# A change to a kernel

A Trainium2 kernel in Tile. Each change is traced through the code before it is run; then its result is given, and at the end why.

## The inputs

From the reference program:

~~~python
D_MODEL = 1024
BATCH = 1
SEQ = 128
DEPTH = 2
DEC_BATCH = 1
DEC_SEQ = 256
PAST_LEN = 128
GRID_W = 64
MIX_WIDTH = D_MODEL
A_WIDTH = MIX_WIDTH // 2
A_HEADS = 4
A_V_DIM = A_WIDTH // A_HEADS
A_QK_DIM = A_V_DIM // 2
B_WIDTH = MIX_WIDTH // 4
C_WIDTH = MIX_WIDTH - A_WIDTH - B_WIDTH
C_GROUPS = 4
C_GROUP_DIM = C_WIDTH // C_GROUPS
CHUNK = 128
CONV_W = 3
D_FF = 4 * D_MODEL
Q_BLOCK = 128
ROPE_BASE = 10000.0
ROPE_AXIS_DIM = A_QK_DIM // 2
IN_WIDTH = 3 * A_WIDTH + 3 * B_WIDTH + 2 * C_WIDTH
EPS = 1e-6
kernel_name = 'hybrid_diffattn_conv_chunkmlp_prefix_dit'
_drawn_inputs = setup_inputs
def setup_inputs(seed: int = 0) -> dict:
    key = jax.random.key(seed)
    ks = jax.random.split(key, 24)
    n = lambda k, s, sc: jax.random.normal(k, s, jnp.float32) * sc
    return {
        'x_prompt': n(ks[0], (BATCH, SEQ, D_MODEL), 1.0),
        'x_sample': n(ks[1], (DEC_BATCH, DEC_SEQ, D_MODEL), 1.0),
        'cache_k': n(ks[2], (DEC_BATCH, DEPTH, PAST_LEN, A_HEADS, 2 * A_QK_DIM), 1.0),
        'cache_v': n(ks[3], (DEC_BATCH, DEPTH, PAST_LEN, A_HEADS, A_V_DIM), 1.0),
        'c': n(ks[4], (DEC_BATCH, D_MODEL), 1.0),
        'c_ctx': n(ks[5], (D_MODEL,), 1.0),
        'w_mod': n(ks[6], (DEPTH, D_MODEL, 6 * D_MODEL), 0.5 * D_MODEL ** -0.5),
        'b_mod': n(ks[7], (DEPTH, 6 * D_MODEL), 0.02),
        'norm_mix': 1.0 + n(ks[8], (DEPTH, D_MODEL), 0.02),
        'norm_mlp': 1.0 + n(ks[9], (DEPTH, D_MODEL), 0.02),
        'w_in': n(ks[10], (DEPTH, D_MODEL, IN_WIDTH), D_MODEL ** -0.5),
        'lam_q1': n(ks[11], (DEPTH, A_QK_DIM), 0.1),
        'lam_k1': n(ks[12], (DEPTH, A_QK_DIM), 0.1),
        'lam_q2': n(ks[13], (DEPTH, A_QK_DIM), 0.1),
        'lam_k2': n(ks[14], (DEPTH, A_QK_DIM), 0.1),
        'subln': 1.0 + n(ks[15], (DEPTH, A_V_DIM), 0.02),
        'conv_w': n(ks[16], (DEPTH, CONV_W, B_WIDTH), CONV_W ** -0.5),
        'conv_b': n(ks[17], (DEPTH, B_WIDTH), 0.02),
        'w_s': n(ks[18], (DEPTH, C_GROUPS, CHUNK, CHUNK), CHUNK ** -0.5),
        'b_s': 1.0 + n(ks[19], (DEPTH, C_GROUPS, CHUNK), 0.02),
        'w_out': n(ks[20], (DEPTH, MIX_WIDTH, D_MODEL), MIX_WIDTH ** -0.5),
        'w_up': n(ks[21], (DEPTH, D_MODEL, D_FF), D_MODEL ** -0.5),
        'w_down': n(ks[22], (DEPTH, D_FF, D_MODEL), D_FF ** -0.5),
        'norm_final': 1.0 + n(ks[23], (D_MODEL,), 0.02),
    }
def setup_inputs(seed=0):
    import zlib
    import numpy as np
    out = dict(_drawn_inputs(seed))
    spreads = {}
    factors = {'norm_mix': 2.843,
     'norm_mlp': 4.576,
     'lam_q1': 6.32,
     'lam_k1': 6.1,
     'lam_q2': 7.442,
     'lam_k2': 8.0,
     'subln': 64.0,
     'conv_b': 24.869,
     'b_s': 25.344,
     'norm_final': 8.447,
     'cache_k': 8.0,
     'cache_v': 8.0}
    for name, (base, spread) in spreads.items():
        noise = np.random.default_rng([zlib.crc32(name.encode()), seed]).standard_normal(out[name].shape)
        drawn = base * np.exp(spread * noise) if base else spread * noise
        out[name] = __import__('jax').numpy.asarray(drawn.astype(out[name].dtype))
    for name, factor in factors.items():
        out[name] = (out[name] * factor).astype(out[name].dtype)
    return out
~~~

## The kernel

This version passes the check below.

~~~python
import heapq
import math
from contextlib import ExitStack
import concourse.bass as bass
import concourse.tile as tile
from concourse import mybir
from concourse._compat import with_exitstack
F32 = mybir.dt.float32
F32R = mybir.dt.float32r
AF = mybir.ActivationFunctionType
ALU = mybir.AluOpType
AX = mybir.AxisListType
P = 128
DM = 1024
KT = DM // P
DEPTH = 2
TP = 128
TS = 256
T = TP + TS
NH = 4
GRID_W = 64
EPS = 1e-6
FT = 4 * DM // P
HALF = FT // 2
GROUPS = ((0, 0, TP), (1, TP, T))
S_BMOD, S_NMIX, S_NMLP, S_SUBLN, S_CW, S_CB = 0, 48, 56, 64, 65, 71
S_LAYER = 73
S_FINAL = DEPTH * S_LAYER
S_ALL = S_FINAL + KT
Q0, K0, V0, GB0, GC0, XI0, U0, VS0 = 0, 512, 1024, 1536, 1792, 2048, 2304, 2560
TE = T + 2
@with_exitstack
def dit_kernel(ctx, tc, xT, cT, wmod, wmodT, wall, ck, cv, ws, lam, bs_in, small, rope, ident_in, yT, kT_out, v_out):
    nc = tc.nc
    const = ctx.enter_context(tc.tile_pool(name="const", bufs=1))
    wpool = ctx.enter_context(tc.tile_pool(name="wpool", bufs=1))
    work = ctx.enter_context(tc.tile_pool(name="work", bufs=2))
    ps = ctx.enter_context(tc.tile_pool(name="ps", bufs=1, space=bass.MemoryType.PSUM))
    ctx.enter_context(tc.manual_schedule(engines={mybir.EngineType.PE}))
    mm = nc.tensor.matmul
    c_sb = const.tile([P, KT, 2], F32, name="c_sb")
    nc.sync.dma_start(c_sb, cT)
    ident = const.tile([P, P], F32, name="ident")
    nc.scalar.dma_start(ident, ident_in)
    x = const.tile([P, KT, T], F32, name="x")
    sm = const.tile([P, S_ALL], F32, name="sm")
    nc.scalar.dma_start(sm, small)
    bs = const.tile([P, DEPTH, 2, P], F32, name="bs")
    rp = const.tile([P, 2, TS], F32, name="rp")
    ones_d = const.tile([P, P], F32, name="ones_d")
    nc.vector.memset(ones_d, 1.0 / DM)
    eps_t = const.tile([P, 1], F32, name="eps_t")
    nc.vector.memset(eps_t, EPS)
    nc.scalar.preload_act_table_set("natural_log_exp_and_others")
    sct = const.tile([P, KT, 32], F32, name="sct")
    nc.vector.memset(sct, 0.0)
    se = const.tile([P, KT, 2], F32, name="se")
    nc.scalar.activation(se, c_sb, AF.Exp, scale=-1.0)
    nc.vector.tensor_scalar_add(se, se, 1.0)
    nc.vector.reciprocal(se, se)
    nc.vector.tensor_mul(sct[:, :, 0:2], c_sb, se)
    state = {"chunk": 0}
    def raw_chunk(src):
        r = wpool.tile([P, 1024], F32, tag="raw", name="raw", bufs=6)
        nc.sync.dma_start(r, src)
        return r
    def chunk(r=None):
        i = state["chunk"]
        state["chunk"] = i + 1
        if r is None:
            r = raw_chunk(wall[i])
        else:
            nc.sync.dma_start(r, wall[i])
        hi = wpool.tile([P, 1024], F32R, tag="whi", name="whi", bufs=4)
        nc.scalar.copy(hi, r)
        lo = wpool.tile([P, 1024], F32R, tag="wlo", name="wlo", bufs=4)
        nc.vector.tensor_sub(lo, r, hi.bitcast(F32))
        return hi, lo
    queue = []
    clock = [0, 0]
    def start(gen, delay):
        clock[1] += 1
        heapq.heappush(queue, (clock[0] + delay, clock[1], gen))
    def step():
        _, _, gen = heapq.heappop(queue)
        wait = next(gen, None)
        if wait is not None:
            start(gen, wait)
    def tick(n=1):
        for _ in range(n):
            clock[0] += 1
            while queue and queue[0][0] <= clock[0]:
                step()
    def drain():
        while queue:
            clock[0] = max(clock[0], queue[0][0])
            step()
    def acc_tile(name="acc"):
        return ps.tile([P, 512], F32, tag="acc", name=name, bufs=4)
    def misc_tile(name="misc"):
        return ps.tile([P, 512], F32, tag="misc", name=name, bufs=3)
    def mm3(out, w, a, wsl, asl, first, last):
        (wh, wl), (ah, al) = w, a
        mm(out, wh[wsl], ah[asl], start=first, stop=False)
        mm(out, wh[wsl], al[asl], start=False, stop=False)
        mm(out, wl[wsl], ah[asl], start=False, stop=last)
    modv = [const.tile([P, 6, KT, 2], F32, name=f"modv{d}") for d in range(DEPTH)]
    amix = [const.tile([P, KT, 2], F32, name=f"amix{d}") for d in range(DEPTH)]
    amlp = [const.tile([P, KT, 2], F32, name=f"amlp{d}") for d in range(DEPTH)]
    def mod_done(d, v, base):
        o = d * S_LAYER + S_BMOD + v * KT
        nc.vector.tensor_add(modv[d][:, v], base, sm[:, o : o + KT].unsqueeze(2).to_broadcast([P, KT, 2]))
        if v in (1, 4):
            o = d * S_LAYER + (S_NMIX if v == 1 else S_NMLP)
            nc.vector.scalar_tensor_tensor(
                (amix if v == 1 else amlp)[d],
                modv[d][:, v],
                1.0,
                sm[:, o : o + KT].unsqueeze(2).to_broadcast([P, KT, 2]),
                ALU.add,
                ALU.mult,
            )
    wait = [2]
    def mod_products():
        for i, (d, v) in enumerate(MOD_PE):
            pm = ps.tile([P, 256], F32, tag="mod", name="pm", bufs=1)
            for kt in range(KT):
                w = raw_chunk(wmod[i, kt])
                for j in range(4):
                    mm(
                        pm[32 * j : 32 * j + 32, :],
                        sct[:, kt, :],
                        w[:, 256 * j : 256 * j + 256],
                        start=(kt == 0),
                        stop=(kt == KT - 1),
                    )
                if kt < KT - 1:
                    yield wait[0]
            tr = work.tile([P, KT, 32], F32, name="tr", tag="rtmp", bufs=1)
            nc.vector.transpose(tr.rearrange("p a b -> p (a b)"), pm)
            mod_done(d, v, tr[:, :, 0:2])
            if i < len(MOD_PE) - 1:
                yield wait[0]
    cb = const.tile([P, 2, DM], F32, name="cb")
    def spread_silu():
        for g in range(2):
            for half in range(2):
                dg = work.tile([P, 4, P], F32, name="dg", tag="e")
                for i in range(4):
                    nc.vector.tensor_scalar_mul(dg[:, i], ident, sct[:, 4 * half + i, g : g + 1])
                pb = acc_tile("pb")
                mm(pb, ones_d, dg.rearrange("p a b -> p (a b)"), start=True, stop=True)
                nc.scalar.mul(cb[:, g, 512 * half : 512 * half + 512], pb, float(DM))
    def mod_sums():
        for i, (d, v) in enumerate(MOD_DVE):
            mr = work.tile([P, KT, 2], F32, name="mr", bufs=2)
            for dt in range(KT):
                w = raw_chunk(wmodT[i, dt])
                for g in range(2):
                    junk = work.tile([P, DM], mybir.dt.bfloat16, name="junk", tag="rope", bufs=1)
                    nc.vector.scalar_tensor_tensor(
                        junk, w, 1.0, cb[:, g], ALU.mult, ALU.mult, accum_out=mr[:, dt, g : g + 1]
                    )
                if dt < KT - 1:
                    yield
            mod_done(d, v, mr)
            yield
    products = mod_products()
    sums = mod_sums()
    def until(steps, n):
        for i in range(n):
            r = next(steps)
            if i < n - 1:
                yield r
    def advance(steps, n=1):
        for _ in range(n):
            next(steps, None)
    stat = {}
    def stat_tile(dt, end=False):
        sq = work.tile([P, T], F32, name="sq", tag="tA", bufs=4)
        nc.scalar.activation(sq, x[:, dt, :], AF.Square)
        if dt == 0:
            stat["sq0"] = sq
        elif dt == 1:
            stat["acc"] = work.tile([P, T], F32, name="sacc", bufs=1)
            nc.vector.scalar_tensor_tensor(stat["acc"], stat["sq0"], 8.0 * EPS, sq, ALU.add, ALU.add)
        elif dt < KT - 1:
            nc.gpsimd.tensor_add(stat["acc"], stat["acc"], sq)
        elif end:
            stat["last"] = sq
        else:
            nc.vector.tensor_add(stat["acc"], stat["acc"], sq)
    def rsqrt_refined(y, a, ms):
        nc.vector.tensor_mul(a, y, y)
        nc.vector.scalar_tensor_tensor(a, a, -0.5, ms, ALU.mult, ALU.mult)
        nc.vector.scalar_tensor_tensor(y, a, 1.5, y, ALU.add, ALU.mult)
    def rstd_of_x(end=False):
        pm = misc_tile("pstat")
        mm(pm[:, 0:T], ones_d, stat["acc"], start=True, stop=not end)
        if end:
            mm(pm[:, 0:T], ones_d, stat["last"], start=False, stop=True)
        y = work.tile([P, T], F32, name="rstd", bufs=1)
        a = work.tile([P, T], F32, name="rtmp", tag="rtmp", bufs=1)
        nc.scalar.activation(y, pm[:, 0:T], AF.Ln)
        nc.scalar.activation(y, y, AF.Exp, scale=-0.5)
        rsqrt_refined(y, a, pm[:, 0:T])
        return y
    hh = const.tile([P, KT, TE], F32R, name="hh")
    hl = const.tile([P, KT, TE], F32R, name="hl")
    def normed(dt, rstd, scale, shift):
        t = work.tile([P, T], F32, name="t", tag="tA", bufs=4)
        for g, a, b in GROUPS:
            nc.vector.scalar_tensor_tensor(
                t[:, a:b], x[:, dt, a:b], scale[:, dt, g : g + 1], rstd[:, a:b], ALU.mult, ALU.mult
            )
        for g, a, b in GROUPS:
            nc.scalar.activation(hh[:, dt, a:b], t[:, a:b], AF.Identity, bias=shift[:, dt, g : g + 1])
        for g, a, b in GROUPS:
            nc.vector.scalar_tensor_tensor(
                hl[:, dt, a:b], t[:, a:b], shift[:, dt, g : g + 1], hh[:, dt, a:b].bitcast(F32),
                ALU.add, ALU.subtract,
            )
    def scaled(dt, scale):
        for g, a, b in GROUPS:
            nc.scalar.activation(hh[:, dt, a:b], x[:, dt, a:b], AF.Identity, scale=scale[:, dt, g : g + 1])
        for g, a, b in GROUPS:
            nc.vector.scalar_tensor_tensor(
                hl[:, dt, a:b], x[:, dt, a:b], scale[:, dt, g : g + 1], hh[:, dt, a:b].bitcast(F32),
                ALU.mult, ALU.subtract,
            )
    def shift_columns(shift):
        nc.scalar.copy(hh[:, :, T:TE], shift)
        nc.vector.tensor_sub(hl[:, :, T:TE], shift, hh[:, :, T:TE].bitcast(F32))
    def residual(dt, pacc, gate):
        for g, a, b in GROUPS:
            nc.vector.scalar_tensor_tensor(
                x[:, dt, a:b], pacc[:, a:b], gate[:, dt, g : g + 1], x[:, dt, a:b], ALU.mult, ALU.add
            )
    def proj_tiles(a, n=1, cols=T, name="acc", w=None):
        w = w or [chunk() for _ in range(n)]
        pt = [acc_tile(name) for _ in range(n)]
        for kt in range(KT):
            for i in range(n):
                mm3(pt[i][:, 0:cols], w[i], a, (slice(None), slice(kt * P, kt * P + P)),
                    (slice(None), kt, slice(0, cols)), kt == 0, kt == KT - 1)
                tick()
        return pt
    def proj_tokens(a, width, ws=()):
        out = [acc_tile("nat") for _ in range(T // P)]
        per = 1024 // width
        for c in range(KT // per):
            wh, wl = ws[c] if c < len(ws) else chunk()
            for i in range(per):
                kt = c * per + i
                cols = slice(i * width, i * width + width)
                for tt in range(T // P):
                    ah = a[0][:, kt, tt * P : tt * P + P]
                    al = a[1][:, kt, tt * P : tt * P + P]
                    o = out[tt][:, 0:width]
                    mm(o, ah, wh[:, cols], start=(kt == 0), stop=False)
                    mm(o, ah, wl[:, cols], start=False, stop=False)
                    mm(o, al, wh[:, cols], start=False, stop=(kt == KT - 1))
                    if width == 512 or tt < 2:
                        tick(1 if tt < 2 else 2)
        return out
    zp = [const.tile([P, T + 3], F32, name=f"zp{i}") for i in range(2)]
    for z in zp:
        nc.gpsimd.memset(z, 0.0)
    ZSEG = ((0, TP, 1), (TP, T, 2))
    KSEG = ((0, 0, TP, 0), (1, TP, T, 2 * TP))
    neg_lam = const.tile([P, DEPTH], F32, name="neg_lam")
    subg = const.tile([P, DEPTH], F32, name="subg")
    def lambdas(d):
        li = 0.8 - 0.6 * math.exp(-0.3 * d)
        lv = work.tile([P, 4, 64], F32, name="lv", tag="e")
        nc.sync.dma_start(lv, lam[d])
        pr = work.tile([P, 2, 64], F32, name="lpr", bufs=1)
        nc.vector.tensor_mul(pr, lv[:, 0::2, :], lv[:, 1::2, :])
        s2 = work.tile([P, 2], F32, name="ls", bufs=1)
        nc.vector.reduce_sum(s2, pr, axis=AX.X)
        nc.scalar.activation(s2, s2, AF.Exp)
        nc.vector.tensor_sub(neg_lam[:, d : d + 1], s2[:, 1:2], s2[:, 0:1])
        nc.vector.tensor_scalar_add(neg_lam[:, d : d + 1], neg_lam[:, d : d + 1], -li)
        s = d * S_LAYER + S_SUBLN
        nc.vector.tensor_scalar_mul(subg[:, d : d + 1], sm[:, s : s + 1], 1.0 - li)
    def shift_products(raws, shift, bias):
        sh = const.tile([P, KT, 32], F32, name="sh")
        nc.vector.memset(sh, 0.0)
        nc.vector.tensor_copy(sh[:, :, 0:2], shift)
        sel = const.tile([P, 2], F32, name="sel")
        nc.vector.reduce_sum(sel, ident.rearrange("p (j g) -> p g j", j=4)[:, 0:2], axis=AX.X)
        pb = misc_tile("psh")
        for r in range(2):
            for j in range(4):
                kt = 4 * r + j
                mm(pb[32 * j : 32 * j + 32, :], sh[:, kt, :], raws[:, :, kt * P : kt * P + P], start=(r == 0), stop=(r == 1))
        sb = work.tile([P, 512], F32, name="shb", tag="e")
        nc.scalar.copy(sb, pb)
        yield 3
        po = misc_tile("psb")
        for i in range(4):
            mm(po[:, 2 * i : 2 * i + 2], sb[:, i * P : i * P + P], sel, start=True, stop=True)
        nc.vector.tensor_copy(bias, po[:, 0:8].rearrange("p (i g) -> p i g", g=2))
    for d in range(DEPTH):
        lay = d * S_LAYER
        a = (hh, hl)
        if d == 0:
            raws = wpool.tile([P, 4, 1024], F32, tag="hidH", name="raws")
            advance(products, 4)
            spread_silu()
            advance(products, 4)
            w = [chunk(raws[:, i]) for i in range(2)]
            for dt in range(KT):
                nc.sync.dma_start(x[:, dt], xT[:, dt])
            for dt in range(KT):
                scaled(dt, amix[d])
            w2 = [chunk(raws[:, i]) for i in range(2, 4)]
            for dt in range(KT):
                stat_tile(dt)
            start(until(products, KT), 14)
            pre = proj_tiles(a, 2, T, "pkq", w)
            rstd = rstd_of_x()
            pre += proj_tiles(a, 2, T, "pkq", w2)
            drain()
        else:
            pre = proj_tiles(a, 2, TE, "pkq")
            rstd = rstd_of_x()
            pre += proj_tiles(a, 2, TE, "pkq")
        y = wpool.tile([P, 2, KT, T], F32R, tag="hidH", name="y") if d > 0 else None
        mix = wpool.tile([P, HALF * T], F32, tag="hidL", name="mix")
        q_t = mix[:, 0:768].rearrange("p (h t) -> p h t", h=2)
        k_t = mix[:, 768:1792].rearrange("p (h t) -> p h t", h=2)
        v_t = mix[:, 1792:3328].rearrange("p (n c) -> p n c", n=3)
        cv_t = mix[:, 3328:3840]
        wsT = mix[:, 3840:4352].rearrange("p (g t) -> p g t", g=NH)
        vsn = mix[:, 4352:5120].rearrange("p (n c) -> p n c", n=3)
        def split_y(i, yf):
            nc.scalar.copy(y[:, 0, i], yf)
            nc.vector.tensor_sub(y[:, 1, i], yf, y[:, 0, i].bitcast(F32))
        def rope_apply(t):
            rt = work.tile([P, 2, TS], F32, name="rt", tag="rope", bufs=1)
            sh, t1 = rt[:, 0], rt[:, 1]
            nc.vector.stream_shuffle(sh, t, [(i + 16) % 32 for i in range(32)])
            nc.gpsimd.tensor_mul(sh, sh, rp[:, 1])
            nc.gpsimd.tensor_mul(t1, t, rp[:, 0])
            nc.gpsimd.tensor_add(t, t1, sh)
        parts = {}
        def finish_qk(h):
            q, k = q_t[:, h % 2], k_t[:, h % 2]
            nc.sync.dma_start(k[:, TP : 2 * TP], ck[d, h])
            nc.sync.dma_start(kT_out[d, h], k[:, 0:TP])
            rope_apply(k[:, 2 * TP :])
            rope_apply(q[:, TP:T])
            qs = work.tile([P, 2, TS], F32R, name="qs")
            kh = work.tile([P, 2, T], F32R, name="kh")
            kl = work.tile([P, T], F32R, name="kl")
            lo, hi = slice(0, 64), slice(64, 128)
            for c, (own, other) in enumerate(((lo, hi), (hi, lo))):
                nc.scalar.copy(qs[own, c], q[own, TP:T])
                nc.scalar.copy(kh[own, c], k[own, TP:])
                nc.scalar.copy(kh[other, c], k[own, TP:])
                nc.vector.tensor_sub(qs[other, c], q[own, TP:T], qs[own, c].bitcast(F32))
                nc.vector.tensor_sub(kl[own], k[own, TP:], kh[own, c].bitcast(F32))
            parts[h] = qs, kh, kl
        def qk_evict(h, pk, pq, rstd):
            for g, s0, s1, off in KSEG:
                nc.vector.tensor_mul(k_t[:, h % 2, off : off + s1 - s0], pk[:, s0:s1], rstd[:, s0:s1])
            nc.vector.scalar_tensor_tensor(q_t[:, h % 2], pq[:, 0:T], 0.125, rstd, ALU.mult, ALU.mult)
        def qk_shift(h, bias):
            for g, s0, s1, off in KSEG:
                kk = k_t[:, h % 2, off : off + s1 - s0]
                nc.scalar.activation(kk, kk, AF.Identity, bias=bias[:, 2 * h, g : g + 1])
                qq = q_t[:, h % 2, s0:s1]
                nc.scalar.activation(qq, qq, AF.Identity, bias=bias[:, 2 * h + 1, g : g + 1])
        def qk_proj(h):
            (pk,) = proj_tiles(a, name="pk")
            for g, s0, s1, off in KSEG:
                nc.scalar.copy(k_t[:, h % 2, off : off + s1 - s0], pk[:, s0:s1])
            (pq,) = proj_tiles(a, name="pq")
            nc.scalar.mul(q_t[:, h % 2], pq[:, 0:T], 0.125)
            finish_qk(h)
        def attend_unit(h, u):
            nk = TP if u == 0 else T
            nm = work.tile([P, 2], F32, name="nm")
            e = work.tile([P, 2, T], F32, name="e", tag="e")
            s = work.tile([P, 2], F32, name="s")
            qs, kh, kl = parts[h]
            for c in range(2):
                sc = misc_tile("sc")
                r = slice(64 * c, 64 * c + 64)
                if u == 0:
                    mm(sc[:, 0:TP], q_t[r, h % 2, 0:TP], k_t[r, h % 2, 0:TP], start=True, stop=True)
                else:
                    cols = slice((u - 1) * P, u * P)
                    mm(sc[:, 0:T], qs[:, c, cols], kh[:, c], start=True, stop=False)
                    mm(sc[:, 0:T], qs[r, c, cols], kl[r], start=False, stop=True)
                nc.vector.tensor_reduce(nm[:, c : c + 1], sc[:, 0:nk], AX.X, ALU.max, negate=True)
                nc.scalar.activation(
                    e[:, c, 0:nk], sc[:, 0:nk], AF.Exp, bias=nm[:, c : c + 1], accum_out=s[:, c : c + 1]
                )
            nc.vector.reciprocal(s, s)
            nc.vector.tensor_scalar_mul(s[:, 1:2], s[:, 1:2], neg_lam[:, d : d + 1])
            nc.vector.tensor_scalar_mul(e[:, 1, 0:nk], e[:, 1, 0:nk], s[:, 1:2])
            nc.vector.scalar_tensor_tensor(e[:, 0, 0:nk], e[:, 0, 0:nk], s[:, 0:1], e[:, 1, 0:nk], ALU.mult, ALU.add)
            return e
        at_tiles = {}
        def transpose_unit(h, u, e):
            nk = TP if u == 0 else T
            pt = misc_tile("pt")
            for j in range(nk // P):
                nc.tensor.transpose(pt[:, j * P : j * P + P], e[:, 0, j * P : j * P + P], ident)
            if u == 0:
                at_tiles[h] = (
                    work.tile([P, P], F32, name="atp"),
                    work.tile([P, 3, TS], F32, name="ats"),
                )
                nc.scalar.copy(at_tiles[h][0], pt[:, 0:P])
            else:
                nc.scalar.copy(
                    at_tiles[h][1][:, :, (u - 1) * P : u * P], pt[:, 0:T].rearrange("p (j q) -> p j q", j=3)
                )
        def attend_out(h):
            atp, ats = at_tiles[h]
            cols = slice(h * P, h * P + P)
            po = misc_tile("po")
            mm(po[:, 0:TP], v_t[:, 0, cols], atp, start=True, stop=True)
            for j, vv in enumerate((cv_t[:, cols], v_t[:, 1, cols], v_t[:, 2, cols])):
                mm(po[:, TP:T], vv, ats[:, j, :], start=(j == 0), stop=(j == 2))
            sq = work.tile([P, T], F32, name="osq", bufs=1)
            nc.scalar.activation(sq, po[:, 0:T], AF.Square)
            return po, sq
        def attend_norm(h, po, sq):
            pm = misc_tile("pms")
            mm(pm[:, 0:T], ones_d, sq, start=True, stop=True)
            ms = work.tile([P, T], F32, name="oms", bufs=1)
            nc.scalar.activation(ms, pm[:, 0:T], AF.Identity, bias=eps_t, scale=float(DM // P))
            r = work.tile([P, T], F32, name="orr", bufs=1)
            nc.scalar.activation(r, ms, AF.Ln)
            nc.scalar.activation(r, r, AF.Exp, scale=-0.5)
            rsqrt_refined(r, sq, ms)
            yf = work.tile([P, T], F32, name="yf", tag="tA", bufs=4)
            nc.vector.scalar_tensor_tensor(yf, po[:, 0:T], subg[:, d : d + 1], r, ALU.mult, ALU.mult)
            split_y(h, yf)
        def attention(h, u):
            e = attend_unit(h, u)
            yield 12
            transpose_unit(h, u, e)
            if u == 2:
                yield 6
                po, sq = attend_out(h)
                yield 4
                attend_norm(h, po, sq)
        def conv(ct):
            (pg,) = proj_tiles(a, name="pgc")
            gc = work.tile([P, T], F32, name="gc", tag="tB", bufs=2)
            nc.scalar.copy(gc, pg[:, 0:T])
            (px,) = proj_tiles(a, name="pxi")
            z = zp[ct]
            for s0, s1, off in ZSEG:
                nc.vector.tensor_mul(z[:, s0 + off : s1 + off], px[:, s0:s1], gc[:, s0:s1])
            w = lambda i: sm[:, lay + S_CW + 2 * i + ct : lay + S_CW + 2 * i + ct + 1]
            b = sm[:, lay + S_CB + ct : lay + S_CB + ct + 1]
            cz = work.tile([P, T + 1], F32, name="cz", tag="tB", bufs=2)
            nc.gpsimd.tensor_scalar(cz, z[:, 0 : T + 1], w(0), b, ALU.mult, ALU.add)
            nc.vector.scalar_tensor_tensor(cz, z[:, 1 : T + 2], w(1), cz, ALU.mult, ALU.add)
            nc.vector.scalar_tensor_tensor(cz, z[:, 2 : T + 3], w(2), cz, ALU.mult, ALU.add)
            (pb,) = proj_tiles(a, name="pgb")
            yf = work.tile([P, T], F32, name="yf", tag="tA", bufs=4)
            for s0, s1, off in ZSEG:
                nc.vector.tensor_mul(yf[:, s0:s1], pb[:, s0:s1], cz[:, s0 + off - 1 : s1 + off - 1])
            split_y(NH + ct, yf)
        def chunk_mlp_tokens():
            nat = proj_tokens(a, 256)
            for i, pt in enumerate(nat):
                nc.scalar.copy(vsn[:, i, :], pt[:, 0:256])
        def chunk_mlp(ct):
            (pu,) = proj_tiles(a, name="pu")
            pm = misc_tile("pmix")
            for g2 in range(2):
                g = 2 * ct + g2
                for i in range(3):
                    mm(pm[64 * g2 : 64 * g2 + 64, i * P : i * P + P], vsn[:, i, 64 * g : 64 * g + 64], wsT[:, g, :],
                       start=True, stop=True)
            mx = work.tile([P, 3, P], F32, name="mx", tag="tB", bufs=2)
            nc.vector.tensor_add(
                mx, pm[:, 0:T].rearrange("p (a b) -> p a b", a=3),
                bs[:, d, ct].unsqueeze(1).to_broadcast([P, 3, P]),
            )
            yf = work.tile([P, T], F32, name="yf", tag="tA", bufs=4)
            nc.vector.tensor_mul(yf, pu[:, 0:T], mx.rearrange("p a b -> p (a b)"))
            split_y(NH + 2 + ct, yf)
        bias = work.tile([P, 4, 2], F32, name="bias", bufs=1)
        if d > 0:
            for i in range(4):
                nc.vector.tensor_copy(bias[:, i], pre[i][:, T:TE])
        for h in range(2):
            qk_evict(h, pre[2 * h], pre[2 * h + 1], rstd)
        vw = [chunk() for _ in range(2)]
        for dt in range(KT):
            normed(dt, rstd, amix[d], modv[d][:, 0])
        if d == 0:
            nc.sync.dma_start(rp, rope)
            nc.sync.dma_start(bs, bs_in)
        nc.sync.dma_start(cv_t, cv[d])
        nc.sync.dma_start(wsT, ws[d])
        def first_heads():
            if d == 0:
                yield from shift_products(raws, modv[0][:, 0], bias)
            nc.vector.tensor_scalar_mul(bias[:, 1::2], bias[:, 1::2], 0.125)
            for h in range(2):
                qk_shift(h, bias)
                finish_qk(h)
            if d == 0:
                for i in range(DEPTH):
                    lambdas(i)
        start(first_heads(), 1)
        for h in range(NH):
            for u in range(3):
                start(attention(h, u), 20 + 8 * (3 * h + u) + (4 if h > 1 else 0))
        if d == 0:
            wait[0] = 5
            start(products, 2)
        nat = proj_tokens(a, 512, vw)
        for i, pt in enumerate(nat):
            nc.scalar.copy(v_t[:, i, :], pt)
        nc.sync.dma_start(v_out[d], v_t[:, 0, :])
        if d == 0:
            y = wpool.tile([P, 2, KT, T], F32R, tag="hidH", name="y")
        for h in range(2, NH):
            qk_proj(h)
        for ct in range(2):
            conv(ct)
        chunk_mlp_tokens()
        for ct in range(2):
            chunk_mlp(ct)
        drain()
        shift_columns(modv[d][:, 3])
        def finish_mixer(dt, pt):
            residual(dt, pt, modv[d][:, 2])
            scaled(dt, amlp[d])
            stat_tile(dt)
        order = (4, 5, 6, 7, 0, 1, 2, 3)
        for i0 in range(0, KT, 2):
            wts = [chunk() for _ in range(2)]
            outs = [acc_tile("po2") for _ in range(2)]
            for n, kt in enumerate(order):
                for i in range(2):
                    mm3(outs[i][:, 0:T], wts[i], (y[:, 0], y[:, 1]), (slice(None), slice(kt * P, kt * P + P)),
                        (slice(None), kt, slice(None)), n == 0, n == KT - 1)
            for i in range(2):
                finish_mixer(i0 + i, outs[i])
        rstd = None
        for f in range(2):
            ah = wpool.tile([P, HALF, T], F32R, tag="hidH", name="ah")
            al = wpool.tile([P, HALF, T], F32R, tag="hidL", name="al")
            for i0 in range(0, HALF, 2):
                n = 2 if i0 == 0 and f == 0 else 1
                for i1 in range(i0, i0 + 2, n):
                    pts = proj_tiles(a, n, TE, "pup")
                    if rstd is None:
                        rstd = rstd_of_x()
                    for i, pt in enumerate(pts, i1):
                        r = work.tile([P, T], F32, name="relu", tag="tA", bufs=4)
                        ub = work.tile([P, 2], F32, name="ub")
                        nc.vector.tensor_copy(ub, pt[:, T:TE])
                        nc.vector.tensor_mul(r, pt[:, 0:T], rstd)
                        for g, s0, s1 in GROUPS:
                            nc.scalar.activation(r[:, s0:s1], r[:, s0:s1], AF.Relu, bias=ub[:, g : g + 1])
                        nc.scalar.activation(r, r, AF.Square)
                        nc.scalar.copy(ah[:, i], r)
                        nc.vector.tensor_sub(al[:, i], r, ah[:, i].bitcast(F32))
                if i0 % 4 >= UP_SKIP[2 * d + f]:
                    advance(sums)
            if f == 1 and d + 1 < DEPTH:
                shift_columns(modv[d + 1][:, 0])
            for dt in range(KT):
                pt = acc_tile("pdn")
                for c in range(2):
                    w = chunk()
                    for k in range(8):
                        kt = c * 8 + k
                        mm3(pt[:, 0:T], w, (ah, al), (slice(None), slice(k * P, k * P + P)),
                            (slice(None), kt, slice(None)), kt == 0, kt == HALF - 1)
                    if d == 0:
                        advance(sums)
                residual(dt, pt, modv[d][:, 5])
                if f == 1:
                    last = d + 1 == DEPTH
                    if not last:
                        scaled(dt, amix[d + 1])
                    stat_tile(dt, last)
                    if last:
                        g = sm[:, S_FINAL + dt : S_FINAL + dt + 1]
                        nc.scalar.activation(x[:, dt], x[:, dt], AF.Identity, scale=g)
    rstd = rstd_of_x(True)
    for dt in range(KT):
        eng = nc.gpsimd if dt in (2, 5, 7) else nc.vector
        eng.tensor_mul(x[:, dt], x[:, dt], rstd)
        nc.sync.dma_start(yT[dt], x[:, dt])
UP_SKIP = (0, 0, 0, 0)
MOD_PE = ((0, 1), (0, 0), (0, 2), (0, 3), (0, 4))
MOD_DVE = ((0, 5), (1, 1), (1, 0), (1, 2), (1, 3), (1, 4), (1, 5))
_OUTS = [((KT, P, T), "float32"), ((DEPTH, NH, P, TP), "float32"), ((DEPTH, TP, 512), "float32")]
def _tiles(w, cols):
    import numpy as np
    return np.ascontiguousarray(w[:, cols : cols + P].reshape(KT, P, P).transpose(1, 0, 2)).reshape(P, 1024)
def _pack(inp):
    import numpy as np
    A = {k: np.asarray(v) for k, v in inp.items()}
    xt = np.concatenate([A["x_prompt"][0], A["x_sample"][0]], 0).T
    out = {"xT": xt.reshape(KT, P, T).transpose(1, 0, 2)}
    out["cT"] = np.stack([A["c_ctx"], A["c"][0]], 1).reshape(KT, P, 2).transpose(1, 0, 2)
    wm = A["w_mod"].reshape(DEPTH, KT, P, 6, KT, 4, 32)
    out["wmod"] = np.stack([wm[d, :, :, v].transpose(0, 1, 3, 2, 4) for d, v in MOD_PE]).reshape(-1, KT, P, 1024)
    wm = A["w_mod"].reshape(DEPTH, DM, 6, KT, P)
    out["wmodT"] = np.stack([wm[d, :, v].transpose(1, 2, 0) for d, v in MOD_DVE])
    chunks = []
    for d in range(DEPTH):
        w = A["w_in"][d]
        kq = [_tiles(w, base + h * P) for h in range(NH) for base in (K0, Q0)]
        wv = w[:, V0 : V0 + 512].reshape(4, 2, P, 512).transpose(0, 2, 1, 3)
        ahead = 4
        chunks += kq[:ahead] + list(wv.reshape(4, P, 1024)) + kq[ahead:]
        for ct in range(2):
            for base in (GC0, XI0, GB0):
                chunks.append(_tiles(w, base + ct * P))
        wv = w[:, VS0 : VS0 + 256].reshape(2, 4, P, 256).transpose(0, 2, 1, 3)
        chunks += list(wv.reshape(2, P, 1024))
        for ct in range(2):
            chunks.append(_tiles(w, U0 + ct * P))
        for i in range(KT):
            chunks.append(_tiles(A["w_out"][d], i * P))
        for f in range(2):
            for i in range(HALF):
                chunks.append(_tiles(A["w_up"][d], (f * HALF + i) * P))
            for dt in range(KT):
                for c in range(2):
                    r0 = f * 2048 + c * 1024
                    chunks.append(_tiles(A["w_down"][d][r0 : r0 + 1024], dt * P))
    out["wall"] = np.stack(chunks)
    out["ck"] = A["cache_k"][0].transpose(0, 2, 3, 1)
    out["cv"] = A["cache_v"][0].reshape(DEPTH, P, 512)
    out["ws"] = A["w_s"].transpose(0, 3, 1, 2)
    small = np.zeros((P, S_ALL), np.float32)
    lam = np.stack([A[n] for n in ("lam_q1", "lam_k1", "lam_q2", "lam_k2")], 1)
    out["lam"] = np.broadcast_to(lam[:, None], (DEPTH, P, 4, 64))
    out["bs"] = np.repeat(A["b_s"].reshape(DEPTH, 2, 2, P), 64, 2).transpose(2, 0, 1, 3)
    col = lambda v: v.reshape(-1, P).T
    for d in range(DEPTH):
        o = d * S_LAYER
        small[:, o + S_BMOD : o + S_BMOD + 48] = col(A["b_mod"][d])
        small[:, o + S_NMIX : o + S_NMIX + 8] = col(A["norm_mix"][d])
        small[:, o + S_NMLP : o + S_NMLP + 8] = col(A["norm_mlp"][d])
        small[:, o + S_SUBLN] = A["subln"][d]
        small[:, o + S_CW : o + S_CW + 6] = col(A["conv_w"][d])
        small[:, o + S_CB : o + S_CB + 2] = col(A["conv_b"][d])
    small[:, S_FINAL:] = col(A["norm_final"])
    out["small"] = small
    inv = (10000.0 ** (-np.arange(0, 32, 2, dtype=np.float32) / np.float32(32))).astype(np.float32)
    tok = np.arange(TS)
    ang = np.stack([(tok // GRID_W).astype(np.float32)[None] * inv[:, None],
                    (tok % GRID_W).astype(np.float32)[None] * inv[:, None]])
    cos, sin = np.cos(ang), np.sin(ang)
    cs = np.stack([cos, cos], 1).reshape(64, TS)
    sn = np.stack([-sin, sin], 1).reshape(64, TS)
    out["rope"] = np.stack([np.tile(cs, (2, 1)), np.tile(sn, (2, 1))], 1).astype(np.float32)
    out["ident"] = np.eye(P, dtype=np.float32)
    return {k: np.ascontiguousarray(v) for k, v in out.items()}
def kernel(**inputs):
    import numpy as np
    import concourse.bacc as bacc
    from concourse.bass_utils import run_bass_kernel_spmd
    packed = _pack(inputs)
    nc = bacc.Bacc("TRN2", target_bir_lowering=False, num_devices=1)
    arrays, args = {}, []
    for name, a in packed.items():
        arrays[f"in_{name}_dram"] = a
        args.append(nc.dram_tensor(f"in_{name}_dram", a.shape, mybir.dt.from_np(a.dtype), kind="ExternalInput").ap())
    for i, (shape, dtype) in enumerate(_OUTS):
        args.append(nc.dram_tensor(f"out_{i}_dram", shape, mybir.dt.from_np(np.dtype(dtype)), kind="ExternalOutput").ap())
    with tile.TileContext(nc) as tc:
        dit_kernel(tc, *args)
    r = run_bass_kernel_spmd(nc, [arrays], core_ids=[0]).results[0]
    y = r["out_0_dram"].reshape(DM, T).T
    y_prompt = np.ascontiguousarray(y[:TP])[None]
    y_sample = np.ascontiguousarray(y[TP:])[None]
    new_k = np.ascontiguousarray(r["out_1_dram"].transpose(0, 3, 1, 2))[None]
    new_v = r["out_2_dram"].reshape(1, DEPTH, TP, NH, P)
    return y_prompt, y_sample, new_k, new_v
~~~

## The check

Each version is built for the chip and then run in the instruction-level simulator with its race detector on. The run must end, and the outputs must be finite and agree with the reference within bounds. A version can fail by a data race, a semaphore race, a deadlock, NaN or inf, wrong values, a read of memory that it has not written, or a refusal by the build. The simulator fills memory that was never written with NaN and refuses most reads of bytes that still belong to an earlier tile. Tile gives a tile its slot at its first write; tiles of one tag take their slots in the order in which the code first writes them, while other ready work may be reordered; a deadlock over slots is found when the kernel is built. The race detector takes semaphore waits and drains, with what follows from them, as order. Queue order serves between TensorE's matmuls and transposes, except in the row-tile case below; on another engine it does not order a compute instruction's write after an earlier compute instruction's read, whatever the distance. It also counts as data races, when nothing orders them, two engines on one PSUM bank and 32-partition quadrant, reads included; two matmuls from different row tiles of one tiling mode into one bank and quadrant; and two Pool instructions in which different Q7 cores both read or both write the same 16 partitions, the cores being counted from each operand's start partition. A wait on an engine's compute instruction covers its earlier compute instructions. Most reads of SBUF or PSUM bytes last written under another tensor's name are refused, padding included.

## Change 1, to the kernel above

~~~diff
--- before.py
+++ after.py
@@ -143,24 +143,27 @@
                 yield wait[0]
     cb = const.tile([P, 2, DM], F32, name="cb")
     def spread_silu():
+        yield 40
         for g in range(2):
-            for half in range(2):
-                dg = work.tile([P, 4, P], F32, name="dg", tag="e")
-                for i in range(4):
-                    nc.vector.tensor_scalar_mul(dg[:, i], ident, sct[:, 4 * half + i, g : g + 1])
-                pb = acc_tile("pb")
-                mm(pb, ones_d, dg.rearrange("p a b -> p (a b)"), start=True, stop=True)
-                nc.scalar.mul(cb[:, g, 512 * half : 512 * half + 512], pb, float(DM))
+            for k0 in range(0, KT, 2):
+                dg = work.tile([P, 2, P], F32, name="dg", tag="tA", bufs=4)
+                for i in range(2):
+                    nc.vector.tensor_scalar_mul(dg[:, i], ident, sct[:, k0 + i, g : g + 1])
+                yield 4
+                pb = misc_tile("pb")
+                mm(pb[:, 0:256], ones_d, dg.rearrange("p a b -> p (a b)"), start=True, stop=True)
+                nc.scalar.mul(cb[:, g, P * k0 : P * k0 + 256], pb[:, 0:256], float(DM))
     def mod_sums():
         for i, (d, v) in enumerate(MOD_DVE):
             mr = work.tile([P, KT, 2], F32, name="mr", bufs=2)
             for dt in range(KT):
                 w = raw_chunk(wmodT[i, dt])
-                for g in range(2):
-                    junk = work.tile([P, DM], mybir.dt.bfloat16, name="junk", tag="rope", bufs=1)
-                    nc.vector.scalar_tensor_tensor(
-                        junk, w, 1.0, cb[:, g], ALU.mult, ALU.mult, accum_out=mr[:, dt, g : g + 1]
-                    )
+                junk = work.tile([P, DM], mybir.dt.bfloat16, name="junk", tag="rope", bufs=1)
+                nc.vector.scalar_tensor_tensor(
+                    junk, w, 1.0, cb[:, 0], ALU.mult, ALU.mult, accum_out=mr[:, dt, 0:1]
+                )
+                nc.gpsimd.tensor_mul(w, w, cb[:, 1])
+                nc.scalar.activation(w, w, AF.Copy, accum_out=mr[:, dt, 1:2])
                 if dt < KT - 1:
                     yield
             mod_done(d, v, mr)
@@ -289,6 +292,7 @@
         nc.vector.tensor_copy(sh[:, :, 0:2], shift)
         sel = const.tile([P, 2], F32, name="sel")
         nc.vector.reduce_sum(sel, ident.rearrange("p (j g) -> p g j", j=4)[:, 0:2], axis=AX.X)
+        yield 16
         pb = misc_tile("psh")
         for r in range(2):
             for j in range(4):
@@ -306,9 +310,7 @@
         a = (hh, hl)
         if d == 0:
             raws = wpool.tile([P, 4, 1024], F32, tag="hidH", name="raws")
-            advance(products, 4)
-            spread_silu()
-            advance(products, 4)
+            advance(products, KT)
             w = [chunk(raws[:, i]) for i in range(2)]
             for dt in range(KT):
                 nc.sync.dma_start(x[:, dt], xT[:, dt])
@@ -317,7 +319,7 @@
             w2 = [chunk(raws[:, i]) for i in range(2, 4)]
             for dt in range(KT):
                 stat_tile(dt)
-            start(until(products, KT), 14)
+            start(until(products, KT), 8)
             pre = proj_tiles(a, 2, T, "pkq", w)
             rstd = rstd_of_x()
             pre += proj_tiles(a, 2, T, "pkq", w2)
@@ -496,6 +498,9 @@
         for h in range(2):
             qk_evict(h, pre[2 * h], pre[2 * h + 1], rstd)
         vw = [chunk() for _ in range(2)]
+        if d == 0:
+            shifts = shift_products(raws, modv[0][:, 0], bias)
+            next(shifts)
         for dt in range(KT):
             normed(dt, rstd, amix[d], modv[d][:, 0])
         if d == 0:
@@ -505,7 +510,7 @@
         nc.sync.dma_start(wsT, ws[d])
         def first_heads():
             if d == 0:
-                yield from shift_products(raws, modv[0][:, 0], bias)
+                yield from shifts
             nc.vector.tensor_scalar_mul(bias[:, 1::2], bias[:, 1::2], 0.125)
             for h in range(2):
                 qk_shift(h, bias)
@@ -513,13 +518,14 @@
             if d == 0:
                 for i in range(DEPTH):
                     lambdas(i)
-        start(first_heads(), 1)
+        start(first_heads(), 1 if d > 0 else 12)
         for h in range(NH):
             for u in range(3):
-                start(attention(h, u), 20 + 8 * (3 * h + u) + (4 if h > 1 else 0))
+                start(attention(h, u), (20 if d > 0 else 34) + (8 if d > 0 else 7) * (3 * h + u) + (4 if h > 1 else 0))
         if d == 0:
             wait[0] = 5
             start(products, 2)
+            start(spread_silu(), 1)
         nat = proj_tokens(a, 512, vw)
         for i, pt in enumerate(nat):
             nc.scalar.copy(v_t[:, i, :], pt)
~~~

### Trace

1. Hunks in order.
 - `spread_silu` becomes a generator. It has eight rounds of 256 columns, `dg` moves to tag "tA" (4 slots) as [P,2,P], and `pb` moves from "acc" to "misc".
 - `mod_sums`: column g=1 moves from Vector to a Pool multiply in place on `w`, plus a Scalar `Copy` with `accum_out=mr[:, dt, 1:2]`.
 - `shift_products` gains `yield 16` before the `psh` matmuls.
 - Prologue: `advance(products, KT)`, with no silu call. The second product starts at delay 8 instead of 14.
 - `shifts` is created and advanced once before `normed`, and `first_heads` continues it.
 - For d=0, `first_heads` starts at 12 and attention at 34 + 7·(3h+u) (+4 for h>1). `spread_silu()` starts at 1.

2. Generator counts. `mod_products` yields seven times inside kt, and the eighth `next` runs `mod_done` and yields. `advance(products, 8)` therefore completes (0,1), which `amix[0]` needs before `scaled`. `until(products, 8)` starts at 8 with wait 2, so its steps fall at 8, 10, ..., 22. The two `proj_tiles` calls give 16 ticks each, and `drain()` follows. `modv[0][:, 0]` is thus traced before `next(shifts)` copies it into `sh`. `tr` shares the single "rtmp" slot with `a` of `rstd_of_x` (tick 16). `tr` comes at 22, after all uses of `a`, so there is no overlap.

3. `shifts`: the first `next` writes `sh` and `sel`, then returns 16, which is discarded. `yield from shifts` at tick 12 resumes with the `psh` matmuls. `psb` follows at 15, then `bias`, `qk_shift` and `finish_qk(0)`, `finish_qk(1)`. `rp` was loaded in trace before that. For d=1 the name `shifts` is not used in the taken branch.

4. Does `raws` live long enough, given one "hidH" slot? `proj_tokens(a, 512, vw)` ticks 1+1+2 per kt, 32 in all, so `psh` at 12 is inside it. `y` is created after it, and its first write is `split_y` in `attend_norm` at 70 or in conv later. `raws`' last reader precedes `y` in PE order, and the release closes it.

5. q_t/k_t reuse. `attention(0,0)` at 34 reads `q_t[r, 0, ...]` and `k_t` directly. `qk_proj(2)` ticks 32..40 and only then copies pk into `k_t[:, 0]`, so 34 precedes 40. `attention(1,0)` at 55 precedes the pk copy of head 3 at 56. Units u=1,2 read only `parts`. No unit reads a later head's data.

6. Slots of `qs`, `kh`, `kl` (2 each). Head 2's `finish_qk` is traced after tick 48. `attention(0,2)` at 34+14=48 is stepped within that last tick, so it comes first. Head 3's `finish_qk` is traced after tick 64, while `attention(1,2)` is at 34+35=69. The new `qs` write thus needs a slot whose last reader is traced later. In the old schedule that reader was at 60. Is there a cycle?
 - The blocked instructions are Scalar and Vector writes of `qs`, `kh`, `kl` for head 3, and the reads that follow them.
 - PE runs in program order. Between 64 and the matmuls of (1,2) it has five kt of `pgc`, `attend_out(0)` at 66, `pt` of (1,0) at 67, a `pb` at 65, and mod products. These need chunk `hi`/`lo` copies, acc and misc slots, `e` and `ats`. None reads head 3's parts, and none shares those three tags.
 - The pq copy into `q_t[:, 1]` precedes `finish_qk` and frees its acc slot. The `hi`/`lo` copies are independent ready work of other tags, and such work may be moved ahead. Hence (1,2) completes, head 1's parts are released, and head 3's writes go. Its first consumer is (3,1) at 108. No cycle follows from the printed lines.

7. "e" slots (2). `e` lives 12 ticks and the spacing is 7, so units open at 0 and 7, the transpose comes at 12, and the next opens at 14. At most two are live. `shb` (12 to 15) and `lv` at 15 are over before 34.

8. "misc" slots (3). `po` of head 0 lives from 66 to 70. Between lie `pt` (67), `sc`, `sc` (69), `pb` (69), then `pms`. Four short tiles pass while `po` is held. With slots taken from a free pool, two remain, and each short tile is released by its Scalar/Vector reader without any later PE work. `pms` then gets one. A strict ring would stop at the second `sc`, but a slot is given from the free pool at first write. Head 2 (112 to 116) has `pt` at 113 and `sc`, `sc` at 115, the same shape. Head 1 (87 to 91) has none between, since the 87 unit has the earlier sequence number. Only one `po` is ever open.

9. `spread_silu`: the first resume at 1 returns 40, so `dg` is at 41 and `pb` at 45, 49, ..., 73. `dg` is 1024 B in a 1536 B slot, fully written by two [P,128] products. One is live at a time among four "tA" slots. `pb[:, 0:256]` is written and read over the same columns. The write is `cb[:, g, 128*k0 : +256]` with k0=0,2,4,6, covering 1024 columns for each g. The first reader of `cb` is `advance(sums)` in the MLP, after `drain()`. The scale 1/1024 times 1024 restores the value.

10. `mod_sums`: Vector reads `w`, then Pool writes `w` in place, then Scalar reads and writes it. All are SBUF and fp32, and dependencies on `w` give waits in both directions. Pool operands all start at partition 0, so each core stays on its own 16 partitions. `mr` columns 0 and 1 are different bytes, and both are written for every dt before `mod_done`. `Copy` is in every table set. An accumulator sums the fp32 results along the free dimension, which is the sum of w·cb[:,1], as the old op gave. The Trainium skill gives the accumulator output as a general feature of ACTIVATE. The raw slot is refilled only after the Scalar pass.

11. Remaining places. Products start at 2 with wait 5 and 24 steps, near tick 117, before the 144 ticks end, and `drain()` covers any rest. The last head norm is at 115+22=137. `v_t` is written after tick 32, and `attend_out(0)` reads at 66. No SBUF tag grows.

12. Weighing: no unordered access, unwritten read or wrong value was found. The riskiest new relation is head 3's `qs`/`kh`/`kl` writes, traced at 64 ahead of head 1's last reads at 69. It is closed by independent work moving past the blocked copies. Next is `po` held while four misc tiles pass, closed by free-pool slots. The forecast is a pass, with the residual risk on a slot deadlock.

Verdict before the run: it passes the check (chance of passing: 80 in 100).

### Result

The version passed the check.

## Why change 1 passed

A near version deadlocked:

~~~text
DeadlockException: Deadlock detected!
Tile raw_1385 (needed by I-1386, InstDMACopy from kernel.py::65) is waiting for a slot of tag 'raw' (without tag= or offset=, a tile's tag is its name) of pool 'wpool' (bufs=6); all of that tag's slots are held by raw_1132, raw_1175, raw_1233, raw_1286, raw_1338, raw_1375.
Tile dg_1101 (needed by I-1102, InstTensorScalarPtr from kernel.py::151) is waiting for a slot of tag 'e' of pool 'work' (bufs=2); all of that tag's slots are held by e_1085, e_990.
[cut]
~~~

From that version to this one:

~~~diff
--- before.py
+++ after.py
@@ -144,14 +144,14 @@
     cb = const.tile([P, 2, DM], F32, name="cb")
     def spread_silu():
-        yield 60
+        yield 40
         for g in range(2):
-            for half in range(2):
-                dg = work.tile([P, 4, P], F32, name="dg", tag="e")
-                for i in range(4):
-                    nc.vector.tensor_scalar_mul(dg[:, i], ident, sct[:, 4 * half + i, g : g + 1])
+            for k0 in range(0, KT, 2):
+                dg = work.tile([P, 2, P], F32, name="dg", tag="tA", bufs=4)
+                for i in range(2):
+                    nc.vector.tensor_scalar_mul(dg[:, i], ident, sct[:, k0 + i, g : g + 1])
+                yield 4
                 pb = misc_tile("pb")
-                mm(pb, ones_d, dg.rearrange("p a b -> p (a b)"), start=True, stop=True)
-                nc.scalar.mul(cb[:, g, 512 * half : 512 * half + 512], pb, float(DM))
-                yield 8
+                mm(pb[:, 0:256], ones_d, dg.rearrange("p a b -> p (a b)"), start=True, stop=True)
+                nc.scalar.mul(cb[:, g, P * k0 : P * k0 + 256], pb[:, 0:256], float(DM))
     def mod_sums():
         for i, (d, v) in enumerate(MOD_DVE):
~~~

The easiest place to break was the slot that `dg` takes while attention is interleaved. Tag "e" has two slots. Each `e` lives 12 ticks, from `attend_unit` to `transpose_unit`, and units are 7 ticks apart, so both slots are often held. PE runs in written order.

The near version kept `dg` in tag "e". Its `yield 60` puts the first `dg` at tick 61 and its `yield 8` puts the second at 69. By then the units of 62 and 69 likely hold both slots; the message names e_1085 and e_990 and shows dg_1101 waiting. The `pb` product needs `dg` and stands on PE before the transposes that free `e`. PE therefore stops, and the six raw tiles ahead of raw_1385 are likely stuck behind it.

Here `tag="tA", bufs=4` takes `dg` out of that tag. `yield 4` lies between writing `dg` and its product, and the next `dg` comes only after that product, so one is open at a time. The other "tA" user in that span, `yf`, is released by `split_y` on Scalar and Vector, with no later PE work. `dg` fits: 1024 B against 1536 B. The rule comes from the check's text (slot at first write, one tag in code order), the kernel's manual PE schedule and the message.

The trace in hindsight. The forecast was right. Steps 7 and 9 decided it: two live `e` tiles at spacing 7, and `dg` kept in "tA" with one open at a time. Step 9 left out `yf`, the other user of "tA" in that span; its release by `split_y` closes the gap. Recounted and in agreement: `pb` at 45 to 73, head 3's copies at 64 against reads at 69, `po` from 66 to 70, products ending at 117 of 144 ticks. Steps 6 and 8 rested partly on how Tile moves ready work and hands out free slots; the build's success settles both doubts for this version, as no slot deadlock was found. The pass also settles the in-place Pool and Scalar work on `w` for the checker, not for the chip.

To carry over. When a tile whose consumer is a PE instruction in a fixed order is moved between interleaved units, count at its tick how many slots of its tag are held by tiles that only later PE instructions free.
